# A change to a kernel

A Trainium2 kernel in raw Bass. Each change is traced through the code before it is run; then its result is given, and at the end why.

## The inputs

From the reference program:

~~~python
D_MODEL = 1024
BATCH = 1
SEQ = 256
DEPTH = 2
N_MIXERS = 2
N_MAMBA = (DEPTH + 1) // 2
N_MOBA = DEPTH // 2
SSM_EXPAND = 2
SSM_D_INNER = SSM_EXPAND * D_MODEL
SSM_HEAD_DIM = 64
SSM_HEADS = SSM_D_INNER // SSM_HEAD_DIM
SSM_GROUPS = 8
SSM_HEADS_PER_GROUP = SSM_HEADS // SSM_GROUPS
SSM_STATE = 128
SSM_CONV = 4
SSM_CHUNK = 256
SSM_CONV_DIM = SSM_D_INNER + 2 * SSM_GROUPS * SSM_STATE
SSM_IN_DIM = SSM_D_INNER + SSM_CONV_DIM + SSM_HEADS
ATTN_HEAD_DIM = 64
ATTN_HEADS = D_MODEL // ATTN_HEAD_DIM
MOBA_BLOCK = 256
MOBA_TOPK = 3
MOBA_Q_CHUNK = 16
ALIBI_MAX_BIAS = 8.0
D_FF = 2816
RMS_EPS = 1e-6
N_A_LAYERS = (DEPTH + 1) // 2
N_B_LAYERS = DEPTH // 2
Q_BLOCK = 128
SB_HEADS = 16
SB_HEAD_DIM = D_MODEL // SB_HEADS
DSA_HEADS = 16
DSA_LATENT = 128
DSA_V_DIM = D_MODEL // DSA_HEADS
IDX_HEADS = 8
IDX_DIM = 64
TOPK_MAX = 256
DSA_IN = DSA_HEADS * DSA_LATENT + DSA_LATENT + IDX_HEADS * IDX_DIM + IDX_DIM + IDX_HEADS
NUM_BUCKETS = 32
MAX_DISTANCE = 128
CONV_W = 3
def setup_inputs(seed=0):
    out = dict(first_inputs(seed))
    for name, value in second_inputs(seed + 1).items():
        if name != "x":
            out[name + "_2"] = value
    return out
def setup_inputs(seed=0):
    import zlib
    import numpy as np
    out = dict(_drawn_inputs(seed))
    spreads = {}
    factors = {'ssm_conv_b': 6.287,
     'ssm_d': 5.198,
     'ssm_norm_w': 3.286,
     'ada_b_2': 3.425,
     'norm_mix_2': 3.035,
     'norm_ffn_2': 2.69,
     'dsa_q_norm_2': 8.0,
     'dsa_k_norm_2': 8.0,
     'ffn_conv_b_2': 8.0}
    for name, (base, spread) in spreads.items():
        noise = np.random.default_rng([zlib.crc32(name.encode()), seed]).standard_normal(out[name].shape)
        drawn = base * np.exp(spread * noise) if base else spread * noise
        out[name] = __import__('jax').numpy.asarray(drawn.astype(out[name].dtype))
    for name, factor in factors.items():
        out[name] = (out[name] * factor).astype(out[name].dtype)
    return out
~~~

## The kernel

This version passes the check below. Parts that the changes do not touch are left out, as marked.

~~~python
from contextlib import ExitStack
import numpy as np
import concourse.bass as bass
from concourse import mybir
F32 = mybir.dt.float32
F32R = mybir.dt.float32r
BF16 = mybir.dt.bfloat16
ALU = mybir.AluOpType
ACT = mybir.ActivationFunctionType
AX = mybir.AxisListType
P = 128
T = 256
D = 1024
KT = D // P
DFF = 2816
HD = 64
NFB = DFF // 256
# ... lines 18 to 25 left out
RESCALED = 6
# ... lines 27 to 35 left out
STAGES = ["ffn", "mamba", "ffn", "ffn", "moba", "ffn", "sb", "cffn", "dsa", "cffn"]
NJOB = len(STAGES)
GROUP_HEADS = 4
GROUPS = {"ffn": NFB, "cffn": NFB, "mamba": 8, "moba": 4, "sb": 4, "dsa": 4}
NBLK = {"ffn": 3 * NFB, "cffn": 3 * NFB, "mamba": 32, "moba": 16, "sb": 16, "dsa": 15}
# ... lines 41 to 52 left out
PARAMS, NPARAM = offsets(PARAM_COLS)
# ... lines 54 to 57 left out
def constants():
# ... lines 59 to 74 left out
    put("fold", p % 32 == c % 32)
# ... lines 76 to 83 left out
    put("onehot", np.arange(32)[:, None] == bucket[None, :])
    return out
def score_bank(kind, i):
# ... lines 87 to 92 stand in the diff
        for q in range(16):
            out.append(("item", 16 * (job - 1) + q))
            if q == 1:
                out, held = out + held, []
        out += [("fold", (job, 0)), ("fold", (job, 1))]
        held = [("fold", (job, 2)), ("fold", (job, 3))]
# ... lines 99 to 105 left out
    for st in MODS_OF:
# ... lines 107 to 116 left out
class Plan:
    def __init__(self, stages):
# ... lines 119 to 123 left out
        for st, kind in enumerate(stages):
# ... lines 125 to 130 left out
            for st in range(len(stages)):
                self.base[name].setdefault(st, 0)
            self.base[name][len(stages)] = total[name]
# ... lines 134 to 143 stand in the diff
            out |= {"silu": g, "mul": g, "ahi": g, "alo": g}
        if kind == "cffn":
            out |= {"cid": 2 * g, "tap1": 2 * g, "tap2": 2 * g}
        if kind == "mamba":
# ... lines 148 to 151 left out
        if kind in ("moba", "sb", "dsa"):
            out |= {"sc": 4 * g, "qev": g, "lg": 4 * g, "ptp": 4 * g, "ptc": 4 * g, "pv": 2 * g,
                    "ahi": 2 * g, "alo": 2 * g}
        if kind in ("moba", "sb"):
            out |= {"kev": g, "vev": g}
        if kind in ("moba", "dsa"):
            out |= {"mx": 4 * g, "nm": 4 * g, "ex": 4 * g, "rc": 4 * g, "prs": 4 * g}
        if kind == "sb":
            out |= {"ab": 4 * g, "ea": 4 * g, "la": 4 * g, "lk": 4 * g, "prb": 4 * g, "arg": 4 * g}
        if kind == "dsa":
            out |= {"bm": g - 1, "qev2": g, "pre": 3, "wir": 1, "wic": 1, "wip": 1, "relp": 1, "wiv": 1, "relv": 1, "ix": 8, "rel": 8,
                    "isc": 10, "top": 32, "msk": 2, "ksq": 1, "kss": 1, "klr": 2, "gkq": 1, "kn": 1,
                    "ltp": 1, "ltc": 1, "qsq": 2 * g, "qss": g, "qlr": 2 * g, "ol": 2 * g, "olc": 2 * g, "wu": g}
        return out
class Steps:
    def __init__(self, eng, plan, sems):
        self.eng, self.plan, self.sems = eng, plan, sems
        self.trips = 1
    def loop(self, a, b):
        self.trips = b - a
        with self.eng.Fori(a, b) as i:
            yield i
        self.trips = 1
    def inc(self, name, ins):
        ins.then_inc(self.sems[name], 1)
        self.plan.tally[name] = self.plan.tally.get(name, 0) + self.trips
        return ins
    def wait(self, name, st, i=0, a=0, b=0):
        v = self.plan.base[name][st] + b + 1
        v = i * a + v if a else v
        if isinstance(v, int) and v <= 0:
            return
        self.eng.wait_ge(self.sems[name], v)
    def block(self, st, i=0, a=0, b=0):
        return self.plan.first[st] + b + i * a
def build(nc, weights, mods, params, consts, xin, out, stages=None):
    stages = stages or STAGES
    plan = Plan(stages)
    NST = len(stages)
    with ExitStack() as ctx:
        def sb(name, shape, dt=F32):
            return ctx.enter_context(nc.sbuf_tensor(name, shape, dt))
# ... lines 194 to 200 left out
        h_hi = sb("h_hi", [P, KT, T], F32R)
# ... lines 202 to 205 left out
        def h_lo(kk):
            return h_lo_rest[:, kk - 1, :] if kk else h_lo_first[:, :]
        work = sb("work", [P, KT * T])
        work3 = work[:, :].rearrange("p (k t) -> p k t", k=KT)
# ... lines 210 to 212 left out
        modv = sb("modv", [P, NJOB, 24])
# ... lines 214 to 220 left out
        rstd = sb("rstd", [P, T])
# ... lines 222 to 232 left out
        bank = [ctx.enter_context(nc.psum_tensor(f"bank{n}", [P, 512], F32)) for n in range(8)]
        scratch = nc.dram_tensor("scratch", (16, 384), F32, kind="Internal").ap()
        biases = nc.dram_tensor("biases", (P, 16, T), F32, kind="Internal").ap()
        def sem(name):
            return ctx.enter_context(nc.semaphore("s_" + name))
        sems = {n: sem(n) for n in list(plan.total) + ["blk", "whi", "wlo", "macc", "const", "cact", "xst", "late", "mo", "go", "gmods", "half", "half_lo", "part"]}
# ... lines 239 to 274 left out
        sqa = view(3840, 2, T)
# ... lines 276 to 287 left out
        S = work[:, 0:1536].rearrange("p (h c) -> p h c", h=4)
# ... lines 289 to 304 left out
        block = ctx.enter_context(nc.Block())
        @block.sync
        def _(eng):
            k = Steps(eng, plan, sems)
            for n in range(KT - 2):
                if n >= 4:
                    eng.wait_ge(sems["mo"], n - 3)
                eng.dma_start(first_mod[n % 4], mods[n][:, 0:2048]).then_inc(s_mo[n % 4], 16)
# ... lines 313 to 316 left out
            for n, (chunk, c) in enumerate(LATE_MODS):
                eng.wait_ge(sems["mo"], chunk - 3)
                eng.dma_start(first_mod[chunk % 4][:, c], mods[chunk][:, c]).then_inc(s_late_mod[n], 16)
# ... lines 320 to 328 left out
            def load_mod(q):
                if q < 16 * (NST - 1):
# ... lines 331 to 335 left out
                    if q in HELD and q % 4 < 2:
                        k.wait("fold", 2, b=2 + q % 4)
                    eng.dma_start(modw[q % 4], mods[KT + q // 2][:, half * 1536:(half + 1) * 1536]).then_inc(s_modw[q % 4], 16)
# ... lines 339 to 356 left out
            for m in range(KT):
                eng.wait_ge(sems["xup"], plan.base["xup"][NST - 1] + m + 1)
# ... lines 359 to 361 left out
        def _(eng):
            k = Steps(eng, plan, sems)
# ... lines 364 to 381 left out
            def gate_weights(rnd):
# ... lines 383 to 386 left out
                for n in range(4):
                    eng.dma_start(gatew[:, n, :], mods[4 * rnd + n][:, 2048:3072]).then_inc(s_gate, 16)
            def split(st, i=0, a=0, b=0):
                g = k.block(st, i, a, b + AHEAD)
                if g >= plan.nblk:
# ... lines 392 to 398 left out
                k.wait(name[0], st, i, a, b)
                return k.inc(name[1], eng.activation(out_, out_, ACT.Exp, scale=-0.5))
            def norm(st):
# ... lines 402 to 410 stand in the diff
                    if final:
                        k.inc("sq", eng.activation(sq2[:, m, :], x[:, m, :], ACT.Square, scale=par_("gfin", m, 1)))
                if st == 0:
                    first_split()
                k.wait("ss", st)
                if not final:
                    rs(rstd[:, :], bank[6][:, 0:T], 1.0 / D, eps_c, ("ln", "rstd"), st)
                else:
                    k.inc("ln", eng.activation(rstd[:, :], bank[6][:, 0:T], ACT.Ln, bias=eps_c, scale=1.0 / D))
                    k.wait("ln", st)
                    k.inc("ms2", eng.activation(rstd2, rstd[:, :], ACT.Exp, scale=-1.0))
                    k.inc("rstd", eng.activation(rstd[:, :], rstd[:, :], ACT.Exp, scale=-0.5))
                    k.wait("ms2", st, b=1)
                    rs(rstd2, rstd2, 1.0 / D, eps_c, ("ln", "rstd"), st, b=1)
                for m in range(KT):
                    k.wait("t", st, b=m)
                    k.inc("hhi", eng.activation(h_hi[:, m, :], work3[:, m, :], ACT.Identity,
                                                bias=modv[:, st, m:m + 1]))
# ... lines 429 to 431 left out
            def ffn(st):
                def gate(i, a, b):
                    split(st, i, a, b)
                    eng.wait_ge(sems["blk"], k.block(st, i, a, b) + 1)
# ... lines 436 to 442 left out
                def hi(i, a, b):
                    final = i == NFB - 1
                    if (a or b) and not final:
                        eng.wait_ge(sems["blk"], k.block(st, i, a, b) + 1)
# ... lines 447 to 460 left out
            def cffn(st):
# ... lines 462 to 472 left out
                def gate(i, a, b):
                    split(st, i, a, b)
                    eng.wait_ge(sems["blk"], k.block(st, i, a, b) + 1)
                    taps(i, 0)
                def up(i, a, b):
# ... lines 478 to 480 left out
                    eng.wait_ge(sems["blk"], k.block(st, i, a, b) + 1)
                    taps(i, 1)
                def hi(i, a, b):
                    final = i == NFB - 1
                    if (a or b) and not final:
                        eng.wait_ge(sems["blk"], k.block(st, i, a, b) + 1)
# ... lines 487 to 499 left out
            def done(st, i, a, b):
                eng.wait_ge(sems["blk"], k.block(st, i, a, b) + 1)
            def mamba(st):
# ... lines 503 to 573 left out
            def heads(st, kind):
# ... lines 575 to 601 left out
                def pt(i, h):
                    if h % 2 == 0:
                        k.wait("pv", st, i, 2, -2 + h // 2 - 1)
                    if kind == "sb":
                        k.wait("arg", st, i, 4, h - 4)
# ... lines 607 to 630 left out
                def body(i, a, b, more):
# ... lines 632 to 636 left out
                    if kind == "dsa":
                        k.wait("qev", st, i, 1, 0)
# ... lines 639 to 644 left out
                    if kind == "dsa":
                        evac("qev2", Q[:, 2:4, :], bank[5])
                        k.wait("qev2", st, i, 1, 0)
# ... lines 648 to 660 left out
                        k.wait("qss", st, i, 1, 0)
# ... lines 662 to 709 left out
            def sparse_front(st):
                two = dict(a=2)
# ... lines 712 to 750 left out
        def _(eng):
            k = Steps(eng, plan, sems)
# ... lines 753 to 767 left out
            def late_split(st, part):
                g, c = plan.first[st] + 1, (slice(0, 1536), slice(1536, 2048))[part]
                eng.wait_ge(sems["whi"], g + 1)
                eng.tensor_tensor(w_lo[g % NW][:, c], raw[g % NRAW][:, c], w_hi[g % NW][:, c],
                                  ALU.subtract).then_inc(sems[("part", "wlo")[part]], 1)
            def first_split(part):
                c = (slice(0, 1024), slice(1024, 2048))[part]
                eng.wait_ge(sems[("half", "whi")[part]], 1)
                eng.tensor_tensor(w_lo[0][:, c], raw[0][:, c], w_hi[0][:, c],
                                  ALU.subtract).then_inc(sems[("half_lo", "wlo")[part]], 1)
            def fold(j, n):
# ... lines 779 to 785 left out
                else:
                    k.wait("fold", j, b=n - 2)
                    k.inc("fold", eng.tensor_reduce(folded[j % 3][:, f],
                                                    flat.rearrange("p (b c) -> p b c", c=32), AX.X, ALU.add))
# ... lines 790 to 799 left out
            def item(q):
                m, c = macc[:, 1536 * (q % 2):1536 * (q % 2 + 1)], cact[:, KT + q // 2:KT + q // 2 + 1]
                eng.wait_ge(s_modw[q % 4], 16 * (q // 4) + 16)
                if q % 16 < 2:
                    if q < 2:
                        k.wait("mods", 0)
                    else:
                        k.wait("fold", q // 16, b=q % 2)
# ... lines 808 to 822 left out
            def first_gate_fold(n):
# ... lines 824 to 826 left out
                else:
                    eng.tensor_reduce(gfold, gtr.rearrange("p (b c) -> p b c", c=32), AX.X,
                                      ALU.add).then_inc(sems["go"], 1)
# ... lines 830 to 836 left out
            def modulation(st):
                k.wait("mods", st)
                mv = modv[:, st, :]
                if st:
                    ins = tiles(st, 0, 24, 0)
                else:
                    eng.wait_ge(s_head, 16)
                    ins = eng.tensor_tensor(mv[:, 0:16], bank[7][:, 0:16], par_("modb", 0, 16), ALU.add)
                ins.then_inc(sems["xst"], 1)
                eng.wait_ge(sems["xst"], 2 * st + 1)
                if st and stages[st] == "ffn":
                    eng.tensor_scalar(mv[:, 16:24], mv[:, 16:24], 0.5, None, ALU.mult)
                eng.tensor_scalar(gs[:, st, :], mv[:, 8:16], 1.0, None, ALU.add).then_inc(sems["xst"], 1)
                eng.wait_ge(sems["xst"], 2 * st + 2)
                k.inc("modv", eng.tensor_tensor(gs[:, st, :], gs[:, st, :], par_("g", 8 * st, 8), ALU.mult))
            def norm(st):
                final = st == RESCALED
                r = rstd[:, :]
                if not final:
                    k.wait("rstd", st)
                else:
# ... lines 858 to 860 left out
                    k.wait("rstd", st, b=1)
# ... lines 862 to 865 left out
                k.wait("modv", st)
# ... lines 867 to 872 left out
                for m in range(KT):
                    k.wait("hhi", st, b=m)
                    k.inc("hlo", eng.scalar_tensor_tensor(
                        out=h_lo(m), in0=work3[:, m, :], scalar=modv[:, st, m:m + 1],
                        in1=h_hi[:, m, :], op0=ALU.add, op1=ALU.subtract))
                if st:
                    late_split(st, 1)
                if final:
                    for m in range(KT):
                        k.inc("xfin", eng.scalar_tensor_tensor(
                            out=x[:, m, :], in0=x[:, m, :], scalar=par_("gfin", m, 1), in1=rstd[:, :],
# ... lines 884 to 886 left out
            def residual(st):
                if st == 0:
# ... lines 889 to 891 left out
                    eng.tensor_scalar(modv[:, 0, 16:24], modv[:, 0, 16:24], 0.5, None,
                                      ALU.mult).then_inc(sems["go"], 1)
                    eng.wait_ge(sems["go"], KT + 4)
                token = stages[st] == "mamba"
# ... lines 896 to 919 stand in the diff
                        half = bank[two[0] // 2][:, :].rearrange("p (a t) -> p a t", a=2)
                        k.inc("xr", eng.tensor_tensor(work3[:, two[0]:two[0] + 2, :], half,
                                                      r2.unsqueeze(1).to_broadcast([P, 2, T]), ALU.mult))
                        k.wait("xr", st, b=two[0] // 2)
                    for m in two:
# ... lines 925 to 931 stand in the diff
            def ffn(st):
                def gate(i, a, b):
                    split(st, i, a, b)
                def up(i, a, b):
                    split(st, i, a, b)
                    eng.wait_ge(sems["blk"], k.block(st, i, a, b) + 1)
# ... lines 938 to 941 left out
                def lo(i):
                    final = i == NFB - 1
                    k.wait("ahi", st, i, 1, 0)
# ... lines 945 to 950 stand in the diff
                up(0, 0, 1)
                lo(0)
                for n in range(1, NFB):
# ... lines 954 to 961 left out
            def cffn(st):
# ... lines 963 to 965 left out
                def taps(i, up):
                    b, dst = bank[5 if up else 4], cu if up else cg
                    k.wait("cid", st, i, 2, up)
                    for tap, name in ((1, "tap1"), (0, "tap2")):
# ... lines 970 to 972 left out
                        for m in range(2):
                            ins = eng.scalar_tensor_tensor(
                                out=dst[:, m, lag:T], in0=b[:, m * T:(m + 1) * T - lag],
                                scalar=cw(i, 22 * up + m, tap), in1=dst[:, m, lag:T], op0=ALU.mult, op1=ALU.add)
# ... lines 977 to 987 left out
                def lo(i):
                    final = i == NFB - 1
                    k.wait("ahi", st, i, 1, 0)
# ... lines 991 to 997 stand in the diff
                        split(st, i, a, b)
                        lo(i)
                gate(0, 0, 0)
                up(0, 0, 1)
                lo(0)
                for n in range(1, NFB):
# ... lines 1004 to 1009 left out
            def mamba(st):
                two = dict(a=2)
                k.inc("sq0", eng.memset(sqa, 0.0))
# ... lines 1013 to 1042 left out
                def cum():
# ... lines 1044 to 1049 left out
                    lo = slice(32, 64)
# ... lines 1051 to 1089 left out
                def lo(i):
# ... lines 1091 to 1150 left out
            def heads(st, kind):
# ... lines 1152 to 1195 left out
                def arg(i, h):
                    if kind == "sb":
                        k.wait("ptp", st, i, 4, h - 4)
                        k.inc("arg", eng.tensor_tensor(S[:, h, :], S[:, h, :], bank[7 - h % 2][:, 0:384], ALU.subtract))
# ... lines 1200 to 1204 left out
                def mask_bias(i):
# ... lines 1206 to 1208 left out
                    for c0, c1, bb in ((0, 128, 128), (128, 384, 0)):
                        ins = eng.tensor_tensor(masked[:, :, c0:c1], bias[:, :, bb:bb + c1 - c0],
                                                maskb[:, c0:c1].unsqueeze(1).to_broadcast([P, 4, c1 - c0]), ALU.add)
# ... lines 1212 to 1221 stand in the diff
                        if more:
                            out_lo(i, 0)
                            out_lo(i, 1)
                            if i < n - 1:
                                split(st, i, a, b + 2)
                    else:
                        split(st, i, a, b + 2)
                        if more:
                            out_lo(i, 0)
                            arg(i, 2)
                            arg(i, 3)
                            out_lo(i, 1)
                    softmax(i, 0)
                    for h in range(4):
# ... lines 1236 to 1239 left out
                        if h == 3 and kind == "sb" and i == n - 1:
                            arg(n, 0)
                        finish(i, h)
                    if kind == "moba" and more:
# ... lines 1244 to 1265 left out
            def sparse_front(st):
# ... lines 1267 to 1305 left out
                k.inc("msk", eng.tensor_tensor(maskb, isc, con_("causal"), ALU.add))
            programs = {"ffn": ffn, "cffn": cffn, "mamba": mamba, "moba": lambda st: heads(st, "moba"),
                        "sb": lambda st: heads(st, "sb"), "dsa": lambda st: heads(st, "dsa")}
            eng.wait_ge(sems["cact"], 1)
            for n in range(KT - 2):
# ... lines 1311 to 1313 left out
                else:
                    eng.wait_ge(sems["mo"], n)
                    ins = eng.scalar_tensor_tensor(out=macc[:, 0:2048], in0=first_mod[n % 4], scalar=cact[:, n:n + 1],
                                                   in1=macc[:, 0:2048], op0=ALU.mult, op1=ALU.add)
                ins.then_inc(sems["mo"], 1)
            for n, (chunk, cols) in enumerate(LATE_MODS):
                eng.wait_ge(s_late_mod[n], 16)
                eng.wait_ge(sems["mo"], KT - 2 + n)
                for c in (slice(512, 1024), slice(0, 512)) if n == 3 else (cols,):
                    eng.scalar_tensor_tensor(out=macc[:, c], in0=first_mod[chunk % 4][:, c],
                                             scalar=cact[:, chunk:chunk + 1], in1=macc[:, c],
                                             op0=ALU.mult, op1=ALU.add).then_inc(sems["mo"], 1)
            first_split(0)
            modulation(0)
# ... lines 1328 to 1336 stand in the diff
            def begin(st, i, a, b):
                if st == 0 and isinstance(i, int) and i == 0 and b == 0:
                    eng.wait_ge(sems["half_lo"], 1)
                elif st == 0 and isinstance(i, int) and i == 0 and b == 1:
                    eng.wait_ge(sems["whi"], k.block(0, b=1) + 1)
                elif st and isinstance(i, int) and i == 0 and b == 1:
                    eng.wait_ge(sems["part"], st)
                else:
                    eng.wait_ge(sems["wlo"], k.block(st, i, a, b) + 1)
                s = k.block(st, 0 if a % NW == 0 else i, a, b) % NW
# ... lines 1347 to 1351 left out
            def gemm(dst, st, i=0, a=0, b=0, tokens=False, first=False, between=None):
                hi, lo = [w.rearrange("p (k n) -> p k n", k=KT) for w in begin(st, i, a, b)]
                both = [(m, slice(m * P, (m + 1) * P), dst[:, m * T:(m + 1) * T]) for m in range(2)]
                if first:
                    for kk in range(KT):
                        k.wait("hhi", st, b=kk)
                        for m, part, d in both:
                            eng.matmul(d, hi[:, kk, part], h_hi[:, kk, :], start=kk == m == 0, stop=False,
# ... lines 1360 to 1363 left out
                    for kk in range(0 if st else KT):
                        if kk == 4:
                            eng.wait_ge(sems["wlo"], 1)
                        for m, part, d in both:
                            eng.matmul(d, lo[:, kk, part], h_hi[:, kk, :], start=False, stop=False,
                                       skip_group_check=True)
                    for kk in range(KT):
                        k.wait("hlo", st, b=kk)
                        for m, part, d in both:
                            mm = eng.matmul(d, hi[:, kk, part], h_lo(kk), start=False, stop=kk == KT - 1,
                                            skip_group_check=True)
                elif st == 0 and isinstance(i, int) and i == 0 and b == 1:
                    for kk in range(KT):
                        for m, part, d in both:
                            eng.matmul(d, hi[:, kk, part], h_lo(kk), start=kk == m == 0, stop=False,
                                       skip_group_check=True)
                            eng.matmul(d, hi[:, kk, part], h_hi[:, kk, :], start=False, stop=False,
                                       skip_group_check=True)
                    eng.wait_ge(sems["wlo"], k.block(0, b=1) + 1)
                    for kk in range(KT):
                        for m, part, d in both:
                            mm = eng.matmul(d, lo[:, kk, part], h_hi[:, kk, :], start=False, stop=kk == KT - 1,
                                            skip_group_check=True)
                else:
                    for m, part, d in both:
                        if m and between:
                            between()
# ... lines 1391 to 1397 stand in the diff
                                eng.matmul(d, hi[:, kk, part], h_lo(kk), start=True, stop=False)
                                eng.matmul(d, hi[:, kk, part], h_hi[:, kk, :], start=False, stop=False)
                                eng.matmul(d, lo[:, kk, part], h_hi[:, kk, :], start=False, stop=False)
                            else:
                                mm = three(d, hi[:, kk, part], lo[:, kk, part], h_hi[:, kk, :], h_lo(kk),
                                           kk == 0, kk == KT - 1)
                mm.then_inc(sems["blk"], 1)
            def gemm_out(st, i=0, a=0, b=0, ready=None, fresh=False):
                hi, lo = [w.rearrange("p (k n) -> p k n", k=2) for w in begin(st, i, a, b)]
                for kk in range(2):
                    ready(kk)
                    for m in range(KT):
                        part = slice(m * P, (m + 1) * P)
                        mm = three(acc(m), hi[:, kk, part], lo[:, kk, part], a_hi[:, kk, :], a_lo[:, kk, :],
                                   fresh and kk == m % 2 == 0, False, True)
                mm.then_inc(sems["blk"], 1)
            def first_modulation():
# ... lines 1415 to 1418 left out
                k.inc("mods", mm)
            def modulation(st):
                k.wait("fold", st, b=3)
                k.wait("modv", st - 1)
                k.inc("mods", eng.matmul(bank[7][:, 0:96], con_("fold"), folded[st % 3][:, 0:96], start=True, stop=True))
            def squares(st, pair):
                final = st == RESCALED
                for m in (2 * pair, 2 * pair + 1):
                    for r in range(2 if final else 1):
                        k.wait("sq", st, b=(2 * m + r) if final else m)
                        mm = eng.matmul(bank[6][:, r * T:(r + 1) * T], con_("ones"), (sq2 if r else work3)[:, m, :],
                                        start=m == r == 0, stop=m == KT - 1, skip_group_check=True)
                if pair == 3:
# ... lines 1432 to 1438 stand in the diff
                            m, b = what
                            k.wait("sqa", st, b=2 * b + r if kinds == 2 else b)
                        else:
                            m = what
                            k.wait("sq", st, b=2 * m + r if kinds == 2 else m)
                        mm = eng.matmul(bank[6][:, r * T:(r + 1) * T], con_("ones"), (sq2 if r else work3)[:, m, :],
                                        start=n == r == 0, stop=n == len(order) - 1, skip_group_check=True)
                k.inc("ss", mm)
            def fill(st):
                hi = begin(st, 0, 0, 0)[0].rearrange("p (k n) -> p k n", k=KT)
                for n in range(FILL.get(st, 14)):
                    eng.matmul(bank[5][:, 0:T], hi[:, n % KT, 0:P], hi[:, n % KT, :], start=True, stop=True)
            def norm(st):
                if st == 0:
                    for pair in range(4):
                        squares(0, pair)
                    for m in range(2):
                        eng.matmul(bank[5][:, 0:T], con_("ones"), work3[:, m, :], start=True, stop=True)
                    first_modulation()
            def ffn(st):
                kind = stages[st]
                free4, per4, free5, per5 = ("silu", 1, "mul", 1) if kind == "ffn" else ("tap2", 2, "tap2", 2)
# ... lines 1461 to 1475 left out
                for i in k.loop(2, NFB - 1):
                    gate(i, 3, -1)
                    up(i, 3, 0)
                    down(i, 3, 1)
# ... lines 1480 to 1485 stand in the diff
                hi, lo = [w.rearrange("p (k n) -> p k n", k=2) for w in begin(st, 0, 0, NBLK[stages[st]] - 1)]
                k.wait("alo", st, b=2 * GROUPS[stages[st]] - 2)
                for m in range(m0, m1):
                    part = slice(m * P, (m + 1) * P)
                    three(acc(m), hi[:, 0, part], lo[:, 0, part], a_hi[:, 0, :], a_lo[:, 0, :], False, False, True)
            def last(st, ready, early=0, token_squares=None):
                hi, lo = [w.rearrange("p (k n) -> p k n", k=2) for w in begin(st, 0, 0, NBLK[stages[st]] - 1)]
                ffn = stages[st] in ("ffn", "cffn")
                ahi, alo = (z_hi, z_lo) if ffn else (a_hi, a_lo)
                more = st + 1 < NST
                if st == 0:
                    eng.wait_ge(sems["const"], 1)
                    eng.wait_ge(sems["late"], 2)
# ... lines 1499 to 1519 stand in the diff
                    elif m == 7:
                        mm.then_inc(sems["blk"], 1)
                if more and not token:
                    summed_squares(st + 1)
                elif more:
# ... lines 1525 to 1529 left out
            def mamba(st):
                def timestep():
                    k.wait("rstd", st)
                    for kk in range(KT):
                        ws = slice(40 * kk, 40 * kk + 32)
                        mm = three(bank[6][0:32, 0:T], ws_hi[:, ws], ws_lo[:, ws], h_hi[:, kk, :], h_lo(kk),
# ... lines 1536 to 1612 left out
                n = GROUPS["mamba"]
# ... lines 1614 to 1618 left out
                def token_squares():
                    k.wait("yac", st, b=n - 1)
                    eng.matmul(bank[6][:, 0:T], ones, sqa[:, 0, :], start=True, stop=False)
                    k.inc("rs2p", eng.matmul(bank[6][:, 0:T], ones, sqa[:, 1, :], start=False, stop=True))
                k.wait("dec", st, b=4 * n - 1)
# ... lines 1624 to 1640 stand in the diff
                    elif kind == "sb":
# ... lines 1642 to 1651 stand in the diff
                        r, m = slice(HD * (h % 2), HD * (h % 2) + HD), h // 2
                        if kind == "moba":
                            eng.matmul(b[:, 0:P], Q[r, m, 0:P], KB[r, m, 0:P], start=True, stop=True)
                            mm = eng.matmul(b[:, P:384], Q[r, m, P:T], KB[r, m, :], start=True, stop=True)
                        elif kind == "sb":
                            eng.matmul(b[:, 0:T], KB[r, m, 0:P], Q[r, m, :], start=True, stop=True)
                            mm = eng.matmul(b[:, T:384], KB[r, m, P:T], Q[r, m, P:T], start=True, stop=True)
                        else:
                            if h == 3:
                                k.wait("qlr", st, i, 2, 1)
                            if i == 0:
                                k.wait("kn", st)
                            eng.matmul(b[:, 0:P], Q[:, h, 0:P], kn[:, 0:P], start=True, stop=False,
                                       skip_group_check=True)
                            mm = eng.matmul(b[:, P:384], Q[:, h, P:T], kn, start=False, stop=i > 0,
                                            skip_group_check=True)
                            if i == 0:
                                k.wait("msk", st, b=1)
                                mm = eng.matmul(b[:, 0:384], ident_b, maskb, start=False, stop=True,
                                                skip_group_check=True)
                        k.inc("sc", mm)
# ... lines 1673 to 1721 left out
                def body(i, a, b, more):
# ... lines 1723 to 1731 left out
                    if more:
                        k.wait("qev", st, i, 1, 0)
                        values(i, 0)
                        turn(i, 2)
                        turn(i, 3)
                    if kind == "dsa":
                        if more:
# ... lines 1739 to 1754 stand in the diff
                if kind == "dsa":
                    sparse_front(st)
                    body(0, 0, 3, False)
# ... lines 1758 to 1785 left out
                last(st, lambda: k.wait("alo", st, b=2 * n - 1), early=7 if kind == "dsa" else 4)
            def sparse_front(st):
                def index_scores(heads):
                    k.wait("pre", st, b=1 if heads[0] < 4 else 2)
# ... lines 1790 to 1796 left out
                k.wait("modv", st)
# ... lines 1798 to 1802 left out
                o, _ = PARAMS["relb"]
# ... lines 1804 to 1833 left out
def pack(inp):
# ... lines 1835 to 1849 left out
    def ffn(i, j):
# ... lines 1851 to 1856 left out
    def mamba():
# ... lines 1858 to 1878 left out
    mods = np.concatenate([f["mod_w"].reshape(6, D, 3 * D),
                           f["ada_w_2"].reshape(2, D, 2, 3 * D).transpose(0, 2, 1, 3).reshape(4, D, 3 * D)])
    mods = mods.reshape(NJOB * KT, P, 3 * D)
# ... lines 1882 to 1897 left out
    order = [t for g in range(8) for t in (2 * g, 2 * g + 1, 16 + g, 24 + g)]
# ... lines 1899 to 1921 left out
~~~

## The check

Each version is built for the chip and then run in the instruction-level simulator with its race detector on. The run must end, and the outputs must be finite and agree with the reference within bounds. A version can fail by a data race, a semaphore race, a deadlock, NaN or inf, wrong values, a read of memory that it has not written, or a refusal by the build. The simulator fills memory that was never written with NaN and refuses most reads of bytes that still belong to an earlier tile. The race detector takes semaphore waits and drains, with what follows from them, as order. Queue order serves between TensorE's matmuls and transposes, except in the row-tile case below; on another engine it does not order a compute instruction's write after an earlier compute instruction's read, whatever the distance. It also counts as data races, when nothing orders them, two engines on one PSUM bank and 32-partition quadrant, reads included; two matmuls from different row tiles of one tiling mode into one bank and quadrant; and two Pool instructions in which different Q7 cores both read or both write the same 16 partitions, the cores being counted from each operand's start partition. A wait on an engine's compute instruction covers its earlier compute instructions. Most reads of SBUF or PSUM bytes last written under another tensor's name are refused, padding included.

## Change 1, to the kernel above

~~~diff
--- before.py
+++ after.py
@@ -87,6 +87,12 @@
     if kind == "dsa":
         return 4, 6, 5, 7
     return (5, 6, 7, 4) if i else (4, 5, 6, 7)
+def out_order(st):
+    if st + 1 >= len(STAGES) or STAGES[st] == "mamba" or st + 1 == RESCALED:
+        return tuple(range(KT))
+    return 6, 0, 1, 2, 3, 4, 5, 7
+def six_first(st):
+    return out_order(st)[0] == 6
 def side_list(st):
     out, held = [], []
     for job in MODS_OF.get(st, ()):
@@ -134,10 +140,10 @@
         self.total = total
     def steps(self, st, kind):
         g = GROUPS[kind]
-        out = {"fold": 4 if st else 0, "mods": 1, "modv": 1, "pair": 3, "xup": 8, "sq": 8, "ss": 1, "ln": 1, "rstd": 1,
+        out = {"fold": 4 if st else 0, "mods": 1, "modv": 1, "pair": 4 if six_first(st) else 3, "xup": 8, "sq": 8, "ss": 1, "ln": 1, "rstd": 1,
                "t": 8, "hhi": 8, "hlo": 8, "ahi": 0, "alo": 0}
         if st and self.stages[st - 1] != "mamba":
-            out |= {"sqa": 4 if st == RESCALED else 3}
+            out |= {"sqa": 4 if st == RESCALED else 5}
         if st == RESCALED:
             out |= {"sq": 16, "ln": 2, "rstd": 2, "ms2": 4, "xfin": 8}
         if kind in ("ffn", "cffn"):
@@ -402,9 +408,9 @@
                 if st == 0 or stages[st - 1] in ("ffn", "cffn"):
                     eng.preload_act_table_set(EXP_LN)
                 final = st == RESCALED
-                for m in range(KT):
+                for n, m in enumerate(out_order(st - 1) if st else range(KT)):
                     if st:
-                        k.wait("xup", st - 1, b=m)
+                        k.wait("xup", st - 1, b=n)
                     elif m == 0:
                         eng.wait_ge(s_in, 16)
                     k.inc("sq", eng.activation(work3[:, m, :], x[:, m, :], ACT.Square))
@@ -896,24 +902,18 @@
                 if token:
                     k.wait("rs2", st, b=1)
                 nxt = st + 1
-                summed = nxt < NST and not token
                 final = nxt == RESCALED
                 def add_squares(m, other):
-                    for r in range(2 if final else 1):
-                        if other - m == 1:
-                            k.wait("sq", nxt, b=2 * other + r if final else other)
-                        else:
-                            k.wait("sqa", nxt, b=1)
+                    for r in range(2):
+                        k.wait("sq", nxt, b=2 * other + r)
                         s = sq2 if r else work3
                         k.inc("sqa", eng.tensor_tensor(s[:, m, :], s[:, m, :], s[:, other, :], ALU.add))
-                for two in ((0, 1), (2, 3), (4, 5), (6, 7)):
-                    if summed and two[0] == (6 if final else 4):
+                turns = ((6,), (0, 1), (2, 3), (4, 5), (7,)) if six_first(st) else ((0, 1), (2, 3), (4, 5), (6, 7))
+                for n, two in enumerate(turns):
+                    if final and two[0] == 6:
                         add_squares(0, 1)
-                    if summed and two[0] == 6 and not final:
-                        add_squares(2, 3)
-                        add_squares(0, 2)
-                    if two[0] < 6:
-                        k.wait("pair", st, b=two[0] // 2)
+                    if two[-1] < 7:
+                        k.wait("pair", st, b=n)
                     else:
                         eng.wait_ge(sems["blk"], plan.first[st] + NBLK[stages[st]])
                     if token:
@@ -925,7 +925,7 @@
                         k.inc("xup", eng.scalar_tensor_tensor(
                             out=x[:, m, :], in0=work3[:, m, :] if token else acc(m),
                             scalar=modv[:, st, 16 + m:17 + m], in1=x[:, m, :], op0=ALU.mult, op1=ALU.add))
-                if summed and final:
+                if final:
                     add_squares(2, 3)
                 if nxt < NST:
                     late_split(nxt, 0)
@@ -945,6 +945,8 @@
                     k.inc("alo", eng.tensor_tensor(z_lo if final else a_lo[:, :, :], act,
                                                    z_hi if final else a_hi[:, :, :], ALU.subtract))
                 def down(i, a, b):
+                    if i == NFB - 1 and 0 < st < NST - 1:
+                        modulation(st + 1)
                     split(st, i, a, b)
                     lo(i)
                 gate(0, 0, 0)
@@ -991,7 +993,8 @@
                     k.inc("alo", eng.tensor_tensor(z_lo if final else a_lo[:, :, :], act,
                                                    z_hi if final else a_hi[:, :, :], ALU.subtract))
                 def down(i, a, b):
-                    if i == NFB - 1:
+                    if i == NFB - 1 and 0 < st < NST - 1:
+                        modulation(st + 1)
                         lo(i)
                         split(st, i, a, b)
                     else:
@@ -1212,10 +1215,13 @@
                     k.inc("bm", ins)
                 def body(i, a, b, more):
                     split(st, i, a, b)
+                    if kind == "sb" and i == 1:
+                        arg(i, 0)
+                        arg(i, 1)
                     split(st, i, a, b + 1)
                     if kind == "dsa" and more:
                         mask_bias(i)
-                    if more:
+                    if kind == "sb" and i > 1:
                         arg(i, 0)
                         arg(i, 1)
                     if kind == "dsa":
@@ -1328,9 +1334,27 @@
             for st, kind in enumerate(stages):
                 norm(st)
                 programs[kind](st)
-                if st + 1 < NST and kind != "dsa":
+                if st == 0 or kind in ("mamba", "moba", "sb"):
                     modulation(st + 1)
                 residual(st)
+        @block.gpsimd
+        def _(eng):
+            k = Steps(eng, plan, sems)
+            def add(st, m, other):
+                k.inc("sqa", eng.tensor_tensor(work3[:, m, :], work3[:, m, :], work3[:, other, :], ALU.add))
+            for st in range(1, NST):
+                if six_first(st - 1):
+                    k.wait("sq", st, b=1)
+                    add(st, 0, 6)
+                    k.wait("sq", st, b=3)
+                    add(st, 1, 2)
+                    k.wait("sqa", st, b=1)
+                    add(st, 0, 1)
+                    k.wait("sqa", st, b=2)
+                    k.wait("sq", st, b=4)
+                    add(st, 0, 3)
+                    k.wait("sq", st, b=6)
+                    add(st, 4, 5)
         @block.tensor
         def _(eng):
             k = Steps(eng, plan, sems)
@@ -1391,7 +1415,11 @@
                         for kk in range(KT):
                             if m == 0 and kk == 6 and st and isinstance(i, int) and i == 0 and b == 1:
                                 eng.wait_ge(sems["wlo"], k.block(st, b=1) + 1)
-                            if tokens:
+                            if tokens and kk == 0:
+                                eng.matmul(d, h_lo(kk)[:, part], hi[:, kk, :], start=True, stop=False)
+                                eng.matmul(d, h_hi[:, kk, part], hi[:, kk, :], start=False, stop=False)
+                                eng.matmul(d, h_hi[:, kk, part], lo[:, kk, :], start=False, stop=False)
+                            elif tokens:
                                 mm = three(d, h_hi[:, kk, part], h_lo(kk)[:, part], hi[:, kk, :], lo[:, kk, :],
                                            kk == 0, kk == KT - 1)
                             elif kk == 0:
@@ -1432,7 +1460,7 @@
                     k.inc("ss", mm)
             def summed_squares(st):
                 kinds = 2 if st == RESCALED else 1
-                order = [(0, 0), (2, 1), 4, 5, 6, 7] if kinds == 2 else [4, 5, (0, 2), 6, 7]
+                order = [(0, 0), (2, 1), 4, 5, 6, 7] if kinds == 2 else [(0, 3), (4, 4), 7]
                 for n, what in enumerate(order):
                     for r in range(kinds):
                         if isinstance(what, tuple):
@@ -1480,6 +1508,8 @@
                 n = NFB - 1
                 gate(n, 3, -1)
                 up(n, 3, 0)
+                if 0 < st < NST - 1:
+                    modulation(st + 1)
                 down(n, 3, 1)
                 last(st, lambda: k.wait("alo", st, b=n))
             def early_out(st, m0, m1):
@@ -1499,21 +1529,21 @@
                     eng.wait_ge(sems["go"], KT + 2)
                     eng.matmul(bank[7][:, 96:128], con_("fold"), gfold, start=True,
                                stop=True).then_inc(sems["gmods"], 1)
-                if more and not early:
+                if more and not early and (st == 0 or not ffn):
                     modulation(st + 1)
                 if token_squares:
                     for n in range(14):
                         eng.matmul(bank[5][:, 0:T], hi[:, 0, 0:P], hi[:, 0, 0:T], start=True, stop=True)
                 ready()
                 token = stages[st] == "mamba"
-                for m in range(KT):
+                for m in out_order(st):
                     if m == 6 and more and token:
                         squares(st + 1, 0)
                     part = slice(m * P, (m + 1) * P)
                     for kk in range(1 if m < early else 0, 2):
                         mm = three(acc(m), hi[:, kk, part], lo[:, kk, part], ahi[:, kk, :], alo[:, kk, :],
                                    False, False, True)
-                    if m in (1, 3, 5):
+                    if m in (1, 3, 5) or m == 6 and six_first(st):
                         k.inc("pair", mm)
                         if m == 1 and token_squares:
                             token_squares()
@@ -1624,17 +1654,18 @@
                 last(st, lambda: k.wait("alo", st, b=n - 1), token_squares=token_squares)
             def heads(st, kind):
                 n = GROUPS[kind]
-                def query_squares(i):
+                def query_squares(i, heads=(0, 1, 2, 3)):
                     k.wait("ptc", st, i, 4, -2)
-                    for h in range(4):
+                    for h in heads:
                         if h % 2 == 0:
                             k.wait("qsq", st, i, 2, h // 2)
                         for tt in range(2):
                             q2 = qsq[h // 2][:, (h % 2) * T + tt * P:(h % 2) * T + (tt + 1) * P]
                             mm = eng.matmul(bank[7][:, 2 * h + tt:2 * h + tt + 1], q2, con_("ones")[:, 0:1],
                                             start=True, stop=True)
-                    k.inc("qss", mm)
-                def scores(i):
+                    if heads[-1] == 3:
+                        k.inc("qss", mm)
+                def scores(i, heads=(0, 1, 2, 3)):
                     free = {4: ("alo", 2, -1), 5: ("vev", 1, 0), 6: ("ptc", 4, -1), 7: ("ptc", 4, -2)}
                     if i == 0 and kind != "dsa":
                         free[5], free[6] = ("kev", 1, 0), ("vev", 1, 0)
@@ -1642,10 +1673,10 @@
                         free[6], free[7] = ("arg", 4, -1), ("arg", 4, -2)
                     if kind == "dsa":
                         free[4], free[5] = ("ol", 2, -1), ("alo", 2, -1)
-                    k.wait("qev" if kind != "dsa" else "qev2", st, i, 1, 0)
+                    k.wait("qev" if kind != "dsa" or heads == (0, 1) else "qev2", st, i, 1, 0)
                     if kind != "dsa":
                         k.wait("kev", st, i, 1, 0)
-                    for h in range(4):
+                    for h in heads:
                         to = score_bank(kind, i)[h]
                         b = bank[to]
                         k.wait(free[to][0], st, i, *free[to][1:])
@@ -1739,16 +1770,21 @@
                             k.wait("qev2", st, i, 1, 0)
                             lift(i, 0)
                             values(i, 1)
-                        query_squares(i)
-                        if more:
+                            query_squares(i)
                             lift(i, 1)
+                        else:
+                            query_squares(i, (0, 1))
+                            scores(i, (0, 1))
+                            query_squares(i, (2, 3))
+                            scores(i, (2, 3))
                     else:
                         if more:
                             k.wait("kev", st, i, 1, 0)
                         gemm(bank[5 if more else 6], st, i, a, b + 2, tokens=True)
                         if more:
                             values(i, 1)
-                    scores(i)
+                    if more or kind != "dsa":
+                        scores(i)
                     if more:
                         gemm_out(st, i, a, b + (2 if kind == "dsa" else 3),
                                  lambda kk: k.wait("alo", st, i, 2, kk - 2), i == 1)
~~~

### Trace

1. Hunks in order.
   - `out_order`/`six_first`: new output-column order 6,0,1,2,3,4,5,7.
   - `steps`: `pair` becomes 4 where six is first; `sqa` becomes 5 except at `RESCALED`.
   - ScalarE `norm`: squares follow the new order, waiting on `xup` by position.
   - VectorE `residual`: `turns` replaces the pairs; the non-final `add_squares` goes.
   - VectorE `ffn`, `cffn`: `modulation(st + 1)` moves before the last block's work.
   - VectorE attention `body`: `arg` is placed by group.
   - VectorE main loop: modulation only for stage 0, mamba, moba, sb.
   - New GpSimd program: five adds on `work3`, counted on `sqa`.
   - `gemm` with `tokens`: the kk 0 matmuls are reordered.
   - `summed_squares`: order becomes (0,3),(4,4),7.
   - TensorE `ffn` and `last`: modulation moves; `last` uses `out_order` and an extra `pair`.
   - `query_squares`/`scores`: heads split for the last sparse group; banks 4 to 7.

2. Which stages have six first? `STAGES` is ffn, mamba, ffn, ffn, moba, ffn, sb, cffn, dsa, cffn. Stage 1 is mamba, stage 5 precedes `RESCALED = 6`, and stage 9 is last, so these keep the plain order. Stages 0, 2, 3, 4, 6, 7, 8 start with 6. `sqa` therefore has 5 increments for target stages 1, 3, 4, 5, 7, 8, 9, 4 for stage 6, and none for stage 2, whose predecessor is mamba. The new dictionary agrees: `if st and self.stages[st - 1] != "mamba"`. `pair` is 4 or 3 in accord with `m in (1, 3, 5) or m == 6 and six_first(st)`.

3. Does the GpSimd sum read a square too early? ScalarE squares 6,0,1,2,3,4,5,7.
   - `sq` b=1 means two squares, 6 and 0, as `add(st, 0, 6)` needs.
   - b=3 covers 1 and 2 for `add(st, 1, 2)`.
   - `sqa` b=1 means both adds, before `add(st, 0, 1)`.
   - `sqa` b=2 and `sq` b=4 cover slot 0 and square 3.
   - `sq` b=6 covers 4 and 5.
   
   All operands are SBUF, legal for GpSimd, and start at partition 0, so each core keeps its own 16 partitions. The sum in slot 0 holds 0,6,1,2,3; slot 4 holds 4,5; 7 stands alone. TensorE reads slot 0 after `sqa` b=3, slot 4 after b=4, slot 7 after `sq` b=7. Every square enters once.

4. Can `sqa` be met by different engines' increments? VectorE increments it only for stage 6, GpSimd for the others. TensorE waits for all five GpSimd adds of stage 5 before `ss`, and everything in stage 5 that leads to `residual(5)` follows `ss` through `rstd`. The VectorE adds for stage 6 are likewise consumed before stage 6's squares, and GpSimd's stage 7 adds wait for stage 7's `sq`. The sets are chained; no semaphore race there.

5. `residual` on the final path: `turns` is the old four pairs, `add_squares(0, 1)` runs before the turn starting at 6, then `add_squares(2, 3)`. Each does r = 0,1, giving four increments, read as `2 * b + r`. This matches the plan. In six-first stages the turns wait on `pair` n = 0,1,2,3 for (6), (0,1), (2,3), (4,5), and (7) waits for `blk`. `xup` is counted in the same order in which ScalarE waits.

6. Which PSUM banks does the new output order touch? `half = bank[two[0] // 2][:, :].rearrange("p (a t) -> p a t", a=2)` places columns m and m+1 of a pair in one 512-column bank. `gemm_out` starts a bank with `fresh and kk == m % 2 == 0`, the same layout. So `acc(6)` and `acc(7)` are the two halves of bank 3.

   In the old order every VectorE read of a bank came after both its columns were final: `pair` followed m = 1, 3, 5, and bank 3 was read only after the `blk` increment at m = 7.

   Now, for stage 0, TensorE finishes m = 6 and does `k.inc("pair", mm)`. VectorE passes `k.wait("pair", st, b=0)` and runs the `xup` instruction with `in0=... acc(m)`, m = 6, reading bank 3 on all 128 partitions. TensorE meanwhile goes through m = 0,1,2,3,4,5 and then issues `three(acc(7), ...)`, writing the other half of bank 3.

7. Is that write ordered after the read? The read's completion is marked by `xup`. The loop in `last` is fully printed: `squares` only under `token`, `three`, the `pair` increment, `token_squares` only for mamba, the `blk` increment at m = 7. None of those that run in stage 0 waits. `ready()` and the waits for `go`, `late`, `const` stand before the loop, thus before the `pair` increment that releases the read, and cannot cover it. In stage 0, then, TensorE has no wait between `pair` for m = 6 and the m = 7 matmuls.

   Does disjointness help? The Trainium skill's PSUM page states that two engines on one bank and quadrant collide even at disjoint columns, reads included, and the check counts the same. Does distance help? About 36 matmuls of 256 columns lie between, so a typical timing may keep them apart, but elapsed work is no semaphore order. The pair of accesses stays unordered.

8. Later stages repeat it: 2, 3, 4, 6, 7, 8 have the same order. With `early` 4 or 7, column 7 still gets both kk matmuls in `last`, so bank 3 is still written after column 6 is released.

9. Could modulation deadlock first? In middle ffn stages VectorE waits for `mods` before the last `split`, while TensorE waits for `fold` b=3. Where the folds fall depends on the left-out `MODS_OF` lines, so this cannot be closed either way. It concerns stages from 2 on; stage 0 is excluded by `0 < st` and keeps modulation in `last` on TensorE and after the program on VectorE.

10. Remaining places.
    - The kk 0 token matmuls start one group and continue it with `start=False`; the sum is unchanged.
    - The sparse split writes heads 0 and 1 to banks 4 and 6 (`return 4, 6, 5, 7`) after `qev`, and heads 2 and 3 to 5 and 7 after `qev2`. `qss` is incremented once, when `heads[-1] == 3`. Head 3 waits for `qlr`, and its consumer chain then follows `qss`.
    - `arg` for group 1 merely comes before a split and still waits for `ptp`.

11. Weighing: the unordered bank 3 pair appears at the end of stage 0, in fully printed lines, on every schedule as far as semaphore order goes. The possible modulation cycle comes later and is unproven. The forecast is a data race: VectorE's read of `acc(6)` against TensorE's write of `acc(7)`. What could spare it is only a bank check that looks at simulated overlap.

Verdict before the run: it fails with a data race (chance of passing: 14 in 100).

### Result

The version failed with a data race.

~~~text
PsumBankConflict: PSUM bank conflict (core 0): PE WRITE(bank3) and the earlier DVE READ(bank3) both use PSUM bank 3, partitions 0-31, and nothing orders them: the earlier instruction is DVE instruction #147 and engine PE is only synchronized with DVE instructions through #135.
Prior Instruction I-3962 : DVE TensorScalarPtr wait:S[s_pair]>=1 out=[dt.float32@x_set+1536:[[2048, 128], [1, 256]]] in=[dt.float32@bank3_set:[[512, 128], [1, 256]], dt.float32@modv_set+22:[[240, 128], [1, 1]], dt.float32@x_set+1536:[[2048, 128], [1, 256]]] op0=AluOpType.mult reverse0=False op1=AluOpType.add reverse1=False apply_transpose=False is_tensor_scalar_addr=False is_scalar_tensor_tensor=True is_tensor_tensor_scan=False negate_second_output=False  update:S[s_xup]++1
Current Instruction I-7767 :  PE Matmult out=[dt.float32@bank3_set+256:[[512, 128], [1, 256]]] in=[dt.float32r@h_hi_set+256:[[2048, 128], [1, 256]], dt.float32r@w_hi2_set+896:[[2048, 128], [1, 128]]] start_tensor_calc=False stop_tensor_calc=False tile_size=(128, 128) tile_position=(0, 0) 
~~~

## Trying a fix

Steps 6 and 7 found this fault. I-3962 is VectorE's `acc(6)` read, released by `pair` 1 and marked by `xup`; I-7767 is TensorE's write at `bank3_set+256`, `acc(7)`. Step 8's stages share it. A repair must make TensorE wait for the first `xup` before column 7, keeping six first.

~~~diff
--- before.py
+++ after.py
@@ -1538,4 +1538,6 @@
                 token = stages[st] == "mamba"
                 for m in out_order(st):
+                    if m == 7 and six_first(st):
+                        k.wait("xup", st)
                     if m == 6 and more and token:
                         squares(st + 1, 0)
~~~

In six-first stages the first `xup` is the column 6 read, so every column 7 matmul now follows it. That read needs only `pair` 1 and work issued before the loop, so the wait closes no cycle, and no count changes. Two risks rest on left-out lines: folds that fall after the earlier `modulation(st + 1)`, and a buffer in `work` still in use when square 6 is written early. They leave a moderate doubt. Chance of passing: 77 in 100.

The patched version passed the check.

The pass confirms that the `xup` wait orders the bank 3 pair, and that no second fault shows in the simulator; the patched version was not run on a chip. It cures the fault with no more order than needed: column 7 gives up its overlap with the read of column 6, and six still comes first. The doubts about folds and about `work`, which rested on left-out lines, did not come true in this run.

## Why change 1 failed

Order between two engines on one PSUM bank and quadrant has to come from a wait: disjoint halves do not excuse the pair, as the Trainium skill's PSUM page also measures. Before the change bank 3 was protected because VectorE read it only after the `blk` increment at m = 7.

On a chip the PSUM page makes an overlap an error with wrong data. Whether one occurs is open (not run): 36 matmuls separate the write from the release, but the read has no upper time limit.

The trace in hindsight. The forecast was right, and steps 6 and 7 decided it. The count of 36 matmuls (6 columns × 2 × 3) holds if `three`, whose body is left out, issues three. Two side clauses are false, and neither bears on the verdict. Step 1 places the head split in the last sparse group, but it stands in the branch without `more`, which the printed call `body(0, 0, 3, False)` takes for the first group. Step 4 says that the VectorE adds for stage 6 are consumed before stage 6's squares, but `k.wait("sq", nxt, b=2 * other + r)` makes them wait for those squares; they are consumed before stage 6's `ss`, so its conclusion stands.

Step 9 left a modulation deadlock open because of left-out lines. The patched version keeps those modulation lines and ends its run, so the doubt is settled for the simulator. Step 10's equal sum also rests on `three`; the passing run agrees with it. Step 8's later stages were not reported separately; the condition `six_first(st)` in the patch covers all of them.

To carry over. When output columns are reordered so that one half of a PSUM bank is released to a reader early, check that the matmul into the other half waits for that reader, since disjoint columns of one bank and quadrant still conflict.
